# A change to a kernel

A Trainium2 kernel in Tile. Each change is traced through the code before it is run; then its result is given, and at the end why.

## The reference

~~~python
import jax, jax.numpy as jnp
from jax import lax
import numpy as np
D_MODEL = 1024
BATCH = 1
SEQ = 1024
DEPTH = 1
DEC_BATCH = 1
DEC_SEQ = 32
PAST_LEN = 512
CHUNK = 64
C_CONV = D_MODEL // 2
CONV_WIDTH = 31
N_HEADS = 8
HEAD_DIM = 64
D_ATTN = N_HEADS * HEAD_DIM
D_FF = 4 * D_MODEL
Q_BLOCK = 128
LN_EPS = 1e-5
ATTN_SCALE = HEAD_DIM ** -0.5
NEG_INF = -1e30
DN_ALPHA = (2 * DEPTH) ** 0.25
DN_BETA = (8 * DEPTH) ** -0.25
OFF_GLU = 0
OFF_Q = OFF_GLU + 2 * C_CONV
OFF_K = OFF_Q + D_ATTN
OFF_V = OFF_K + D_ATTN
OFF_F = OFF_V + D_ATTN
OFF_G = OFF_F + N_HEADS
D_IN = OFF_G + 2 * D_MODEL
kernel_name = "conformer_conv_fox_gated_hybrid_step"
def _layer_norm(x, g, b):
    xf = x.astype(jnp.float32)
    mu = jnp.mean(xf, axis=-1, keepdims=True)
    var = jnp.mean(jnp.square(xf - mu), axis=-1, keepdims=True)
    y = (xf - mu) * lax.rsqrt(var + LN_EPS) * g.astype(jnp.float32) + b.astype(jnp.float32)
    return y.astype(x.dtype)
def _in_proj(x, w_in, b_f):
    bsz, t, _ = x.shape
    p = jnp.einsum('btd,de->bte', x, w_in)
    u = p[..., OFF_GLU:OFF_GLU + C_CONV] * jax.nn.sigmoid(p[..., OFF_GLU + C_CONV:OFF_Q])
    q = p[..., OFF_Q:OFF_K].reshape(bsz, t, N_HEADS, HEAD_DIM)
    k = p[..., OFF_K:OFF_V].reshape(bsz, t, N_HEADS, HEAD_DIM)
    v = p[..., OFF_V:OFF_F].reshape(bsz, t, N_HEADS, HEAD_DIM)
    logf = jax.nn.log_sigmoid(p[..., OFF_F:OFF_G].astype(jnp.float32) + b_f.astype(jnp.float32))
    g_conv = jax.nn.sigmoid(p[..., OFF_G:OFF_G + D_MODEL])
    g_attn = jax.nn.sigmoid(p[..., OFF_G + D_MODEL:D_IN])
    return u, q, k, v, logf, g_conv, g_attn
def _conv_branch(u_ext, w_dw, b_dw, ln_g, ln_b, w_out):
    y = lax.conv_general_dilated(
        u_ext, w_dw[:, None, :].astype(u_ext.dtype), window_strides=(1,), padding='VALID',
        dimension_numbers=('NWC', 'WIO', 'NWC'), feature_group_count=C_CONV)
    y = jax.nn.silu(_layer_norm(y + b_dw, ln_g, ln_b))
    return jnp.einsum('btc,cd->btd', y, w_out)
def _fox_attend(q, k, v, cq, ck, q_pos, k_pos):
    s = jnp.einsum('bqhd,bkhd->bhqk', q, k).astype(jnp.float32) * ATTN_SCALE
    bias = jnp.swapaxes(cq, 1, 2)[:, :, :, None] - jnp.swapaxes(ck, 1, 2)[:, :, None, :]
    mask = k_pos[None, :] <= q_pos[:, None]
    s = jnp.where(mask, s + bias, NEG_INF)
    p = jax.nn.softmax(s, axis=-1)
    return jnp.einsum('bhqk,bkhd->bqhd', p.astype(v.dtype), v)
def _fox_prompt(q, k, v, logf):
    bsz, t = q.shape[:2]
    c = jnp.cumsum(logf, axis=1)
    k_pos = jnp.arange(t)
    def block(i):
        start = i * Q_BLOCK
        qb = lax.dynamic_slice_in_dim(q, start, Q_BLOCK, axis=1)
        cb = lax.dynamic_slice_in_dim(c, start, Q_BLOCK, axis=1)
        return _fox_attend(qb, k, v, cb, c, start + jnp.arange(Q_BLOCK), k_pos)
    o = lax.map(block, jnp.arange(t // Q_BLOCK))
    return jnp.moveaxis(o, 0, 1).reshape(bsz, t, D_ATTN)
def _fox_sample(q, k, v, logf, cache_k, cache_v, cache_logf):
    bsz, t = q.shape[:2]
    past = cache_k.shape[1]
    k_all = jnp.concatenate([cache_k, k], axis=1)
    v_all = jnp.concatenate([cache_v, v], axis=1)
    c = jnp.cumsum(jnp.concatenate([cache_logf.astype(jnp.float32), logf], axis=1), axis=1)
    o = _fox_attend(q, k_all, v_all, c[:, past:], c, past + jnp.arange(t), jnp.arange(past + t))
    return o.reshape(bsz, t, D_ATTN)
def _tail(x, y_conv, o_attn, g_conv, g_attn, w_attn_out, w_o, ln1_g, ln1_b, w_up, w_down, ln2_g, ln2_b):
    y_attn = jnp.einsum('bte,ed->btd', o_attn, w_attn_out)
    mix = jnp.einsum('btd,de->bte', g_conv * y_conv + g_attn * y_attn, w_o)
    x1 = _layer_norm(DN_ALPHA * x + mix, ln1_g, ln1_b)
    h = jnp.square(jax.nn.relu(jnp.einsum('btd,df->btf', x1, w_up)))
    return _layer_norm(DN_ALPHA * x1 + jnp.einsum('btf,fd->btd', h, w_down), ln2_g, ln2_b)
def setup_inputs(seed: int = 0) -> dict:
    key = jax.random.key(seed)
    ks = jax.random.split(key, 24)
    f32 = jnp.float32
    def nrm(k, shape, scale):
        return jax.random.normal(k, shape, f32) * scale
    return {
        "x_prompt": nrm(ks[0], (BATCH, SEQ, D_MODEL), 1.0),
        "x_sample": nrm(ks[1], (DEC_BATCH, DEC_SEQ, D_MODEL), 1.0),
        "cache_conv": nrm(ks[2], (DEPTH, DEC_BATCH, CONV_WIDTH - 1, C_CONV), 0.5),
        "cache_k": nrm(ks[3], (DEPTH, DEC_BATCH, PAST_LEN, N_HEADS, HEAD_DIM), 1.0),
        "cache_v": nrm(ks[4], (DEPTH, DEC_BATCH, PAST_LEN, N_HEADS, HEAD_DIM), 1.0),
        "cache_logf": jax.nn.log_sigmoid(3.0 + nrm(ks[5], (DEPTH, DEC_BATCH, PAST_LEN, N_HEADS), 1.0)),
        "w_in": nrm(ks[6], (DEPTH, D_MODEL, D_IN), D_MODEL ** -0.5),
        "b_f": 3.0 + nrm(ks[7], (DEPTH, N_HEADS), 0.5),
        "w_dw": nrm(ks[8], (DEPTH, CONV_WIDTH, C_CONV), CONV_WIDTH ** -0.5),
        "b_dw": nrm(ks[9], (DEPTH, C_CONV), 0.02),
        "ln_conv_g": 1.0 + nrm(ks[10], (DEPTH, C_CONV), 0.02),
        "ln_conv_b": nrm(ks[11], (DEPTH, C_CONV), 0.02),
        "w_conv_out": nrm(ks[12], (DEPTH, C_CONV, D_MODEL), C_CONV ** -0.5),
        "w_attn_out": nrm(ks[13], (DEPTH, D_ATTN, D_MODEL), D_ATTN ** -0.5),
        "w_o": nrm(ks[14], (DEPTH, D_MODEL, D_MODEL), DN_BETA * D_MODEL ** -0.5),
        "ln1_g": 1.0 + nrm(ks[15], (DEPTH, D_MODEL), 0.02),
        "ln1_b": nrm(ks[16], (DEPTH, D_MODEL), 0.02),
        "w_up": nrm(ks[17], (DEPTH, D_MODEL, D_FF), D_MODEL ** -0.5),
        "w_down": nrm(ks[18], (DEPTH, D_FF, D_MODEL), DN_BETA * D_FF ** -0.5),
        "ln2_g": 1.0 + nrm(ks[19], (DEPTH, D_MODEL), 0.02),
        "ln2_b": nrm(ks[20], (DEPTH, D_MODEL), 0.02),
    }
def reference(x_prompt, x_sample, cache_conv, cache_k, cache_v, cache_logf,
              w_in, b_f, w_dw, b_dw, ln_conv_g, ln_conv_b, w_conv_out, w_attn_out, w_o,
              ln1_g, ln1_b, w_up, w_down, ln2_g, ln2_b):
    xp, xs = x_prompt, x_sample
    conv_p, k_p, v_p, lf_p = [], [], [], []
    conv_s, k_s, v_s, lf_s = [], [], [], []
    hist = CONV_WIDTH - 1
    for l in range(DEPTH):
        u, q, k, v, logf, gc, ga = _in_proj(xp, w_in[l], b_f[l])
        u_ext = jnp.pad(u, ((0, 0), (hist, 0), (0, 0)))
        y_conv = _conv_branch(u_ext, w_dw[l], b_dw[l], ln_conv_g[l], ln_conv_b[l], w_conv_out[l])
        o_attn = _fox_prompt(q, k, v, logf)
        xp = _tail(xp, y_conv, o_attn, gc, ga, w_attn_out[l], w_o[l],
                   ln1_g[l], ln1_b[l], w_up[l], w_down[l], ln2_g[l], ln2_b[l])
        conv_p.append(u_ext[:, -hist:])
        k_p.append(k)
        v_p.append(v)
        lf_p.append(logf)
        u, q, k, v, logf, gc, ga = _in_proj(xs, w_in[l], b_f[l])
        u_ext = jnp.concatenate([cache_conv[l].astype(u.dtype), u], axis=1)
        y_conv = _conv_branch(u_ext, w_dw[l], b_dw[l], ln_conv_g[l], ln_conv_b[l], w_conv_out[l])
        o_attn = _fox_sample(q, k, v, logf, cache_k[l], cache_v[l], cache_logf[l])
        xs = _tail(xs, y_conv, o_attn, gc, ga, w_attn_out[l], w_o[l],
                   ln1_g[l], ln1_b[l], w_up[l], w_down[l], ln2_g[l], ln2_b[l])
        conv_s.append(u_ext[:, -hist:])
        k_s.append(k)
        v_s.append(v)
        lf_s.append(logf)
    return (xp, xs,
            jnp.stack(conv_p), jnp.stack(k_p), jnp.stack(v_p), jnp.stack(lf_p),
            jnp.stack(conv_s), jnp.stack(k_s), jnp.stack(v_s), jnp.stack(lf_s))
_drawn_inputs = setup_inputs
def setup_inputs(seed=0):
    import zlib
    import numpy as np
    out = dict(_drawn_inputs(seed))
    spreads = {}
    factors = {'cache_logf': 54.624,
     'b_dw': 8.0,
     'ln_conv_g': 23.718,
     'ln_conv_b': 24.564,
     'ln1_g': 2.745,
     'ln1_b': 2.741,
     'ln2_g': 8.194,
     'ln2_b': 8.374,
     'cache_k': 3.655}
    for name, (base, spread) in spreads.items():
        noise = np.random.default_rng([zlib.crc32(name.encode()), seed]).standard_normal(out[name].shape)
        drawn = base * np.exp(spread * noise) if base else spread * noise
        out[name] = __import__('jax').numpy.asarray(drawn.astype(out[name].dtype))
    for name, factor in factors.items():
        out[name] = (out[name] * factor).astype(out[name].dtype)
    return out
~~~

## The kernel

This version passes the check below. Parts that the changes do not touch are left out, as marked.

~~~python
from itertools import chain
from contextlib import ExitStack, contextmanager
import numpy as np
import concourse.bass as bass
from concourse import mybir
from concourse._compat import with_exitstack
F32 = mybir.dt.float32
F32R = mybir.dt.float32r
BF16 = mybir.dt.bfloat16
AF = mybir.ActivationFunctionType
ALU = mybir.AluOpType
AX = mybir.AxisListType
PSUM = bass.MemoryType.PSUM
P = 128
D = 1024
SEQ = 1024
DEC = 32
T = SEQ + DEC
NCH = 3
CH = T // NCH
# ... lines 21 to 26 left out
DH = 64
D_FF = 4096
EPS = 1e-5
ALPHA = 2.0 ** 0.25
BIG = 1e30
KD = D // P
# ... lines 33 to 37 left out
FB = 4
NFB = D_FF // P // FB
# ... lines 40 to 57 left out
RBIAS = 1000
KM = 3
PSUB = (0, 2)
SPOOL = (4, 5)
RSUB = (3, 4, 5, 6, 7)
RDVE = ((0, 1), (2,))
TAIL = (352, 352, 352)
CB = T // 4
NB = 4
# ... lines 67 to 73 stand in the diff
NMARGIN = 2000.0
PRM = {}
NPRM = 0
for _name, _w in (("w_dw", NJ * WID), ("b_dw", NJ), ("lcg", NJ), ("lcb", NJ), ("l1g", KD),
                  ("l1b", KD), ("l2g", KD), ("l2b", KD), ("bf", H)):
    PRM[_name] = NPRM
    NPRM += _w
class Issue:
    def __init__(self, nc):
        self.nc = nc
        self.t = dict.fromkeys(("pe", "act", "dve", "pool", "dma"), 0.0)
        self.at, self.free, self.last = {}, {}, {}
# ... lines 86 to 88 left out
    def run(self, eng, cost, outs, ins):
# ... lines 90 to 99 left out
        for o in outs + ins:
            self.last[o.tensor.name] = max(e, self.last.get(o.tensor.name, 0.0))
    @staticmethod
    def key(ap):
        n = ap.tensor.name
        return (n, ap.offset) if n.startswith(("acc", "ys")) else n
# ... lines 106 to 116 left out
    def service(self):
        self.always()
        groups = set()
        for s in list(self.background):
            if s[2] in groups:
                continue
            while s[1] is not None and self.due(s[1]) <= self.t["pe"]:
                s[1] = next(s[0], None)
            if s[1] is None:
                self.background.remove(s)
            else:
                groups.add(s[2])
    def add(self, gen, group):
        s = [gen, ("pe", 0), group]
        self.background.append(s)
        return s
    def finish(self, last):
        for s in list(self.background):
            if last in self.background and s[2] == last[2]:
                while s[1] is not None:
# ... lines 137 to 142 left out
    def drain(self):
        while self.background:
            s = min(self.background, key=lambda s: max(self.due(s[1]), self.t["dve"] + SLACK))
            s[1] = next(s[0], None)
            if s[1] is None:
                self.background.remove(s)
    def pick(self, n, bias=0.0):
        pool, dve = (max(self.t[e], self.t["pe"] - 500) for e in ("pool", "dve"))
        return "pool" if pool + n * 1.97 + 150 + bias < dve + n * 1.01 + 80 else "dve"
    def step(self, force=False):
        while self.filler:
            f = self.filler[0]
            if f[1] is not None and not force and self.due(f[1]) > self.t["pe"]:
                return False
            more = next(f[0], False)
            if more is False:
                self.filler.pop(0)
# ... lines 160 to 164 left out
    def fill(self, *need):
        while self.due(need) > self.t["pe"] and self.quota >= 1 and self.step():
            self.quota -= 1
    @staticmethod
    def size(ap):
        n = 1
        for d in ap.shape[1:]:
# ... lines 172 to 176 left out
    def dma(self, out, in_, queue=None):
        self.run("dma", max(450, Issue.size(out) * out.shape[0] * 4 / 360), [out], [in_])
        out, in_ = (t.bitcast(F32) if t.dtype == F32R else t for t in (out, in_))
        (queue or self.nc.sync).dma_start(out, in_)
    def mm(self, ps, w, x, start, stop):
        n = self.size(ps)
        self.run("pe", 122 if n == CB else max(107, n / 2.36) if x.dtype != F32 else max(430, n * 1.71), [ps], [w, x])
# ... lines 184 to 187 left out
    def act(self, out, in_, func, bias=None, **kw):
        aps = [] if bias is None else [bias]
        self.run("act", self.size(in_) * 0.81 + (62 if self.psum(in_) else 103) + 93 * len(aps),
                 [out] + [v for k, v in kw.items() if k == "accum_out"], [in_] + aps)
        if bias is not None:
            kw["bias"] = bias
        self.nc.scalar.activation(out, in_, func, **kw)
# ... lines 195 to 197 left out
    def tt(self, out, a, b, op, eng="dve"):
        n = self.size(out)
        self.run(eng, n * 1.01 + 80 if eng == "dve" else n * 1.97 + 150, [out], [a, b])
        (self.nc.vector if eng == "dve" else self.nc.gpsimd).tensor_tensor(out, a, b, op)
# ... lines 202 to 204 left out
    def stt(self, out, a, s, b, op0, op1):
        self.run("dve", self.size(out) * 1.01 + 140, [out], [a, b])
        self.nc.vector.scalar_tensor_tensor(out, a, s, b, op0, op1)
# ... lines 208 to 210 left out
class Slots:
    def __init__(self, issue, pool):
        self.issue, self.pool, self.used = issue, pool, {}
    def tile(self, shape, dtype, name, tag=None, bufs=1):
        if tag is None:
            return self.pool.tile(shape, dtype, name=name)
        t = self.pool.tile(shape, dtype, name=name, tag=tag, bufs=bufs)
        used = self.used.setdefault(tag, [])
        used.append(t.tensor.name)
        if len(used) > bufs:
            self.issue.free[used[-1]] = self.issue.last.get(used[-1 - bufs], 0.0) + 60
        return t
def col(t, k):
    return t[:, k * P:(k + 1) * P]
def f32(t):
    return t.bitcast(F32)
@with_exitstack
def hybrid_layer(ctx: ExitStack, tc, io):
    nc = tc.nc
    I = Issue(nc)
    dma, mm, act, cp, tt, ts, stt = I.dma, I.mm, I.act, I.cp, I.tt, I.ts, I.stt
    ADD, SUB, MUL, MAX, MIN = ALU.add, ALU.subtract, ALU.mult, ALU.max, ALU.min
# ... lines 233 to 236 left out
    ctx.enter_context(tc.manual_schedule(engines={mybir.EngineType.PE, mybir.EngineType.DVE, mybir.EngineType.Activation, mybir.EngineType.Pool}))
    const = ctx.enter_context(pool("const"))
    ring = ctx.enter_context(pool("ring"))
    chunks = [slice(c * CH, (c + 1) * CH) for c in range(NCH)]
    qk_s = {n: tc.dram_tile([H * DH, T], F32, name=f"{n}_s") for n in ("qh", "ql", "kh", "kl")}
    v_s = tc.dram_tile([H, P, NT, P], F32, name="v_s")
    vn_s = tc.dram_tile([H, DEC, P], F32, name="vn_s")
    c_s = tc.dram_tile([4, P, P], F32, name="c_s")
    g_s = tc.dram_tile([16, P, T], F32, name="g_s")
# ... lines 246 to 252 stand in the diff
    eps = const.tile([P, 1], F32, name="eps")
    nc.gpsimd.memset(eps, EPS)
    tiny = const.tile([P, 1], F32, name="tiny")
    act(tiny, eps, AF.Sigmoid)
    def par(name, j):
        return prm[:, PRM[name] + j:PRM[name] + j + 1]
    plan = [io["w_in"][m] for j in range(NJ) for m in (NJ + j, j)]
    plan += [io["w_v"][half, g] for half in range(2) for g in range(2)]
    plan += [io["w_in"][m + j] for j in range(4) for m in (8, 12)]
    plan += [io["w_in"][16 + m] for m in range(16)]
    plan += [io["w_y"][m] for m in range(KD)]
    NWO = len(plan)
    plan += [io["w_o"][m] for m in range(KD)]
# ... lines 266 to 268 left out
    plan += [io["w_down"][fb, og] for og in range(4) for fb in range(NFB - NKB)]
    held = dict(raw=0, parts=0)
    kept = {NWO + m: lambda m=m: [row(7 + m + n, f"{x}_wo{m}") for n, x in enumerate(("whi", "wlo"))] for m in range(1, KD, 2)}
    class Weights:
# ... lines 273 to 275 left out
        def load(self):
            i = len(self.raw)
            held["raw"] += 1
            self.raw.append(ring.tile([P, RW // 2], F32, tag="raw", bufs=RAWB, name=f"raw{i}"))
            w = plan[i // 2]
            n = w.shape[1] // 2
            dma(self.raw[i][:, :n], w[:, i % 2 * n:(i % 2 + 1) * n])
        def split(self):
# ... lines 284 to 291 left out
            n = plan[i // 2].shape[1] // 2
            hi, lo = (t[:, i % 2 * n:(i % 2 + 1) * n] for t in self.parts[-1])
            raw = self.raw[i][:, :n]
            act(hi, raw, AF.Copy)
            tt(lo, raw, f32(hi), SUB, self.engine)
            held["raw"] -= 1
        def ahead(self):
            while len(self.raw) < 2 * self.limit and held["raw"] < RAWB:
                self.load()
            while self.halves < len(self.raw) and I.ready(self.raw[self.halves]) <= I.t["pe"] and \
# ... lines 302 to 305 left out
        def take(self):
            self.ahead()
            i = self.taken
            while self.halves < 2 * i + 2:
# ... lines 310 to 318 left out
    class Sums:
# ... lines 320 to 323 left out
                t = ring.tile([P, RW // 2], F32, tag="raw", bufs=RAWB, name=f"sraw{u}_{i}")[:, :512]
                dma(t, self.units[u][i])
                self.raw[u, i] = t
        def total(self, name, u, a, b, op):
            t = self.pool.tile([P, 512], F32, tag="sum", bufs=4, name=f"{name}_{u}")
            tt(t, a, b, op)
            self.sums[name, u] = t
        def step(self):
# ... lines 332 to 334 left out
            if u < len(self.units):
                raw = [self.raw.get((u, i)) for i in range(4)]
                if o == 2:
                    self.total("s1", u, raw[1], raw[3], ADD)
                    self.total("s2", u, self.sums["s1", u], raw[0], SUB)
                if o == 4:
                    self.total("s3", u, raw[0], raw[1], SUB)
                    self.load(u + 1, 0)
                    self.load(u + 1, 1)
                if o == 5:
                    self.total("s4", u, raw[2], self.sums["s2", u], SUB)
# ... lines 346 to 351 left out
                act(self.parts[n + 5][0], self.src[n + 5], AF.Copy)
            if n + 4 in self.parts:
                hi, lo = self.parts[n + 4]
                tt(lo, self.src[n + 4], f32(hi), SUB)
                if (n + 4) % 7 == 6:
                    self.load((n + 4) // 7 + 1, 3)
            return self.parts.pop(n, None)
    W = Weights()
    units = [[io["w_up"][2 * p + i][:, j * 512:j * 512 + 512] for j in range(2) for i in range(2)] for p in PAIRS]
    units += [[io["w_ds"][b, g, :, i, j, :] for j in range(2) for i in range(2)] for b in range(NKB) for g in range(2)]
    S = Sums(units)
    I.always = W.ahead
    def mm3(ps, terms, late=False, low=False):
# ... lines 365 to 370 left out
        for s, (_, i, j) in enumerate(order):
# ... lines 372 to 377 left out
        for _ in mm3(ps, terms, late):
            I.service()
    xp = ctx.enter_context(pool("x"))
    def row(i, name, dtype=F32R):
        return xp.tile([P, T], dtype, tag=f"x{i}", bufs=1, name=name)
    xh = [row(k, f"xh{k}") for k in range(KD)]
    xl = [row(KD + k, f"xl{k}") for k in range(KD)]
    def on_x(w, c, rows=None):
        return [(col(w[0], k), col(w[1], k), xh[k][:, chunks[c]], xl[k][:, chunks[c]]) for k in range(KD)]
    def gates(tiles, banks, staging, tag, bufs, xh_read=None):
        for m in tiles:
            w = W.take()
            split = xh_read is not None and m == tiles[-1]
            parts = {}
            for c in range(NCH):
# ... lines 393 to 404 left out
                for last in steps:
                    if not last:
                        yield None
                g = staging.tile([P, CH], F32, tag=tag, bufs=bufs, name=f"gt{m}_{c}")
                act(g, ps, AF.Copy)
# ... lines 410 to 413 left out
    with pool("conv") as pv_, pool("a") as pa, pool("pa", space=PSUM) as psa:
        num = [0]
        def bank(name):
            num[0] += 1
            return psa.tile([P, 512], F32, tag="acc", bufs=8, name=f"ps_{name}_{num[0]}")
# ... lines 419 to 452 left out
        for _ in range(WARM):
# ... lines 454 to 621 left out
        for half in range(2):
            ws = [W.take() for g in range(2)]
            for t in range(9):
# ... lines 625 to 640 left out
                hs = slice(4 * half, 4 * half + 4)
# ... lines 642 to 668 left out
        for _ in gates(range(GA), bank, pa, "sig", 4):
# ... lines 670 to 690 left out
    with pool("b") as pb, pool("pb", space=PSUM) as psb:
# ... lines 692 to 703 left out
            return psb.tile([P, 512], F32, tag="acc", bufs=2, name="ps_" + name)
        def load_head(h, i):
            hr = slice(h * DH, (h + 1) * DH)
# ... lines 707 to 721 left out
        def load_cached(g, i):
# ... lines 723 to 725 left out
            hs, hr = slice(2 * g, 2 * g + 2), slice(2 * g * DH, 2 * (g + 1) * DH)
# ... lines 727 to 815 left out
        def fold(pv, n, tag, outs, parts=1, into=None):
# ... lines 817 to 978 left out
    cblocks = [slice(b * CB, (b + 1) * CB) for b in range(NB)]
# ... lines 980 to 995 left out
    def run_sum(cs, m, s, tag, eng="dve"):
# ... lines 997 to 1006 left out
    def squares(sq, t, total, nth, n, tag):
# ... lines 1008 to 1011 left out
        if m == 2:
            total = tmp("lnvar", 2, f"lnvar_{tag}")[:, :n]
# ... lines 1014 to 1020 left out
    def norm_out(cs, tag, s, emit, need=()):
        turned.append(False)
        return norm_steps(cs, tag, s, emit, [s, *need], len(turned) - 1)
    def norm_steps(cs, tag, s, emit, need, nth):
# ... lines 1025 to 1032 left out
        total, sq = None, []
# ... lines 1034 to 1036 left out
        for m, t in enumerate(tiles):
            e = I.pick(n, SBIAS) if tag >= MUS else "dve"
            tt(t, t, mus if e == "pool" else mu, SUB, e)
            total = squares(sq, t, total, nth, n, tag)
# ... lines 1041 to 1046 left out
        act(rstd, var, AF.Sqrt, bias=eps)
        I.recip(rstd, rstd)
        for m in range(KD):
            emit(m, rstd, tiles)
            turned[nth] = m == KD - 1
            yield ("dve", "act", LAG)
    with pool("ps1", space=PSUM) as bank_pool[0]:
        yo = [cbank("yo", "mu", 2)[:, :CB]]
        with pool("y") as py:
# ... lines 1056 to 1060 left out
            order = [(m, b) for m in range(KD) for b in range(NB)]
# ... lines 1062 to 1065 left out
            def y_part(b, m, cs):
                w = yw[m]
                return [(col(w[0], 4 * b + k), col(w[1], 4 * b + k), h[:, cs], l[:, cs])
                        for k, (h, l) in enumerate(zip(yr["so"[b] + "h"], yr["so"[b] + "l"]))]
            def split(y, m, b):
                hi, lo = mt[b].both(m)
                act(hi, y, AF.Copy)
                tt(lo, y, f32(hi), SUB)
            mt = {b: Big(f"m{b}", b) for b in ORDER}
            for n, (m, b) in enumerate(order):
                if b == 0 and 0 < m < KD - 2:
                    load_gates(m + 2, py, 2)
                while first and len(ahead) < (5 if n < YM * NB else 1):
                    fm, fb = first.pop(0)
                    if fm == len(yw):
                        yw.append(W.take())
                    ps = cbank("yc")[:, :CB]
                    dense(ps, y_part(0, fm, cblocks[fb]))
                    ahead.append(ps)
                ps = yo.pop() if yo else cbank("yo", "mu", 2)[:, :CB]
                dense(ps, y_part(1, m, cblocks[b]))
                prod = [g[:, cblocks[b]] for g in g_rows[m]]
                for g in prod:
                    act(g, g, AF.Sigmoid)
                tt(prod[0], yc[m][:, cblocks[b]] if m < YM else ahead.pop(0), prod[0], MUL)
                tt(prod[1], ps, prod[1], MUL)
                tt(prod[0], prod[0], prod[1], ADD)
                if merged:
                    split(*merged.pop())
# ... lines 1095 to 1097 left out
            split(*merged.pop())
        ctx_g.close()
        acc = [row(m, f"acc{m}", F32) for m in range(KD)]
# ... lines 1101 to 1103 left out
        with pool("l1") as ln_pool[0]:
            LNW, LNQ = CB, 2
            for n, m in enumerate(m for m in range(0, KD, 2) if m not in WO_AGAIN):
                kept[NWO + m] = lambda n=n, m=m: [ln_pool[0].tile([P, T], F32R, tag=f"d{n}", bufs=2, name=f"{x}_wo{m}") for x in ("whi", "wlo")]
            xrs = []
            xorder = [(m, b) for g in GROUPS for m in range(KD) for b in g]
            def load_x(i):
                if i < len(xorder):
                    m, b = xorder[i]
                    xrs.append(tmp("xr", 3, f"xr2_{i}"))
                    dma(xrs[-1], io["x"][m, :, cblocks[b]])
            tl, th = {}, {}
            step_b = const.tile([P, 4], F32, name="step_b")
            tt(step_b, prm[:, PRM["l1b"] + 4:PRM["l1b"] + 8], prm[:, PRM["l1b"]:PRM["l1b"] + 4], SUB)
            def combine():
                for n, i in enumerate((2, 1, 3, 4)):
                    tl[i] = [row(8 + 2 * n + k, f"tl{i}_{k}") for k in range(2)]
                t1, t2 = slice(0, 2 * CB), slice(2 * CB, T)
                late = []
                def second():
                    while late:
                        i, k, t, hi = late.pop(0)
                        tt(tl[i][k // 2][:, k % 2 * 2 * CB:(k % 2 + 1) * 2 * CB], t, f32(hi), SUB)
                def put(i, k, t, m, cs):
                    if m not in th:
                        th[m] = row(m, f"th{m}")
                    act(th[m][:, cs], t, AF.Copy)
                    late.append((i, k, t, th[m][:, cs]))
                for k in range(4):
                    a, b, bias = acc[k], acc[4 + k], par("l1b", 4 + k)
                    d3, d2 = (ln_pool[0].tile([P, T], F32, tag="d0", bufs=2, name=f"d{i}_{k}") for i in (3, 2))
                    (d3, d1), (d2, d4) = ((d[:, t1], d[:, t2]) for d in (d3, d2))
                    stt(d3, b[:, t2], step_b[:, k:k + 1], a[:, t2], ADD, SUB)
                    tt(d1, a[:, t2], a[:, t1], SUB)
                    yield
                    second()
# ... lines 1140 to 1142 left out
                    stt(d2, b[:, t2], bias, d1, ADD, SUB)
                    stt(d4, b[:, t1], bias, d2, ADD, SUB)
                    yield
                    second()
# ... lines 1147 to 1149 left out
                second()
# ... lines 1151 to 1155 left out
            for group in GROUPS:
                sums = {}
                for m in range(KD):
                    again = m in wk
                    w = wk[m] if again else W.take()
                    for b in group:
                        load_x(taken + 2)
                        taken += 1
                        ps = cbank("o")[:, :CB]
                        dense(ps, [(col(w[0], k), col(w[1], k), *mt[b].both(k)) for k in range(KD)])
                        stt(acc[m][:, cblocks[b]], xrs.pop(0), ALPHA, ps, MUL, ADD)
                        sums[b] = run_sum(cblocks[b], m, sums.get(b), f"n1_{b}")
# ... lines 1168 to 1171 left out
                for b in group:
                    xc = Big(f"x1_{b}", b)
                    xt[b] = xc
                    def emit(m, rstd, tiles, xc=xc, b=b):
                        stt(tiles[m], tiles[m], par("l1g", m), rstd, MUL, MUL)
                        for m in range(max(m - 1, 0), m if m < KD - 1 else KD):
                            t = tiles[m]
                            hi, lo = xc.both(m)
                            act(hi, t, AF.Identity, bias=par("l1b", m))
                            dma(x1_s[m, :, cblocks[b]], t)
                            stt(lo, t, par("l1b", m), f32(hi), ADD, SUB)
                    x1_norm[b] = (I.add(norm_out(cblocks[b], f"n1_{b}", sums[b], emit), f"n1_{b}"))
            ws, pending = [], []
            def rest():
                if pending:
                    r, f, b = pending.pop(0)
                    act(r, r, AF.Square)
                    sp = ln_pool[0].tile([P, 2, CB], F32R, tag="spp", bufs=2, name=f"spp{f}_{b}")
                    act(sp[:, 0, :], r, AF.Copy)
                    halves.append((sp, r, f, b))
# ... lines 1192 to 1194 left out
            def second_half():
                sp, r, f, b = halves.pop(0)
                tt(sp[:, 1, :], r, f32(sp[:, 0, :]), SUB)
                dma(hp_s[f][:, :, cblocks[b]], sp)
            order = [(f, b) for b in ORDER for f in range(4)] + [(f, b) for f in range(4, 2 * NPL) for b in ORDER]
            sums = combine()
            for n, (f, b) in enumerate(order):
                if len(ws) == f:
                    ws.append(W.take())
                I.finish(x1_norm[b])
                if n >= len(order) - NB:
                    for i in ((0, 1, 2, 3), (), (), ())[n - len(order)]:
                        S.load(0, i)
                    for _ in range((0, 1, 2, 2)[n - len(order)]):
                        S.step()
                ps = cbank("up")[:, :CB]
                dense(ps, [(col(ws[f][0], k), col(ws[f][1], k), *xt[b].both(k)) for k in range(KD)])
# ... lines 1212 to 1218 stand in the diff
                    for _ in range(2):
                        next(sums, None)
                if len(pending) > 1:
                    rest()
                if b == ORDER[-1]:
                    W.drop()
            for _ in sums:
                pass
            while pending:
# ... lines 1228 to 1235 left out
    def product(name, terms):
        ps = pair_bank(name)
        for s, half in enumerate(terms):
            out = ps[:, s, :CB]
            for n, (wh, wl, h, l) in enumerate(half):
# ... lines 1241 to 1243 left out
        return ps[:, :, :CB]
    def x_op(i):
        def get(s, k):
            t1, t2 = cblocks[s], cblocks[2 + s]
# ... lines 1248 to 1250 left out
            return {1: th[k][:, t2], 2: th[4 + k][:, t2], 3: th[k][:, t1], 4: th[4 + k][:, t1]}[n], tl[n][k // 2][:, (k % 2 * 2 + s) * CB:(k % 2 * 2 + s + 1) * CB]
        return get
    loaded, hs = {}, {}
    places = [("quad", 2 + n, 0) for n in range(2)] + [("quad", n, half) for half in range(2) for n in range(2)]
    places += [("quad", 2 + n, 1) for n in range(2)] + [("row",)] + [("own", n) for n in range(3)]
    def unit(name, i):
        kind, *at = places[i]
        if kind == "quad":
            return [quad(at[0], x, at[1], f"{name}_").rearrange("p k t -> p (k t)") for x in "hl"]
        if kind == "row":
            return [row(14 + n, f"{name}_{n}") for n in range(2)]
        where = pw if at[0] < 2 else pd
        return [where.tile([P, T], F32R, tag=f"own{at[0]}{n}", bufs=1, name=f"{name}_{n}") for n in range(2)]
    def load_h():
        n = len(loaded)
        if n < 7 * NKB:
            u = unit(f"hu{n}", n % 12)
            for s in range(2):
                dma(u[s], h_s[n // 7][n % 7][:, s].rearrange("p f h x -> p (f h x)"))
            loaded[n] = u
    def load_hs(f, i):
# ... lines 1272 to 1295 stand in the diff
        def hidden(name):
            return ph.tile([P, 2, CB], F32, tag="r", bufs=8, name=name)
        def parts(r, dst, name, order):
            sp = []
            def first():
                sp.append(ph.tile([P, 2, 2, CB], F32R, tag="sp", bufs=4, name=name))
                act(sp[0].rearrange(order)[:, 0], r, AF.Copy)
            def second():
                hi, lo = (sp[0].rearrange(order)[:, i] for i in range(2))
                tt(lo, r, f32(hi), SUB)
                dma(dst, sp[0] if order.startswith("p s") else sp[0].rearrange("p h s x -> p h (s x)"))
            return first, second
        def operands(name, rs, dst):
            r11, r12, r21, r22 = rs
            t3 = []
            def less(a, b):
                return lambda: tt(a, a, b, SUB)
            def third():
                t3.append(ph.tile([P, 2, CB], F32, tag="t3", bufs=1, name=f"t3_{name}"))
                tt(t3[0], r22, r12, SUB)
            def of(i, r):
                return parts(r, dst(i), f"sp{i}_{name}", "p s h x -> p h s x")
# ... lines 1318 to 1324 left out
        def square(r):
            act(r, r, AF.Relu)
            act(r, r, AF.Square)
        steps = []
        def go(i):
            now = steps.pop(0) if steps else []
# ... lines 1331 to 1339 left out
        for p in PAIRS:
            late = [] if len(steps) < 8 else steps.pop()
            r21 = hidden(f"r21_{p}")
            act(r21, go(0), AF.Copy)
# ... lines 1344 to 1360 left out
            rs, kb, fp = [r11, r12, r21, r22], p // 2 - (NFB - NKB), p % 2
            if kb >= 0:
                steps = operands(f"{p}", rs, lambda i, kb=kb, fp=fp: h_s[kb][i][:, :, fp])
            else:
                (a0, a1), (b0, b1), (c0, c1), (d0, d1) = [
                    parts(rs[q], hp_s[2 * p + q // 2][:, :, q % 2 * 2 * CB:(q % 2 + 1) * 2 * CB], f"spp{q}_{p}", "p h s x -> p h s x")
                    for q in (0, 3, 1, 2)]
                steps = [[a0], [b0, a1], [c0, b1], [d0, c1], [d1]]
        acc = [row(m, f"acc2_{m}", F32) for m in range(KD)]
        aux = [t[:, h * 2 * CB:(h + 1) * 2 * CB] for t in [row(8 + n, f"aux{n}", F32) for n in range(6)] for h in range(2)]
        half1, half2 = slice(0, 2 * CB), slice(2 * CB, T)
        def total(q, i):
            if i in (0, 2, 3):
# ... lines 1374 to 1393 stand in the diff
            tt(c11, c11, a1, ADD)
            tt(a6, a6, a1, ADD)
            yield
            tt(a5, a5, a6, ADD)
            tt(a6, a6, c22, ADD)
            yield
            tt(c21, c21, a6, ADD)
# ... lines 1401 to 1409 stand in the diff
        extra, wd, pw = iter(()), [], None
# ... lines 1411 to 1422 stand in the diff
                    if steps:
                        for f in steps.pop(0):
                            f()
                    elif pw is None:
                        ctx_h.close()
                        pw = ctx.enter_context(pool("w"))
                        w1 = [pw.tile([P, RW], F32R, name=f"w{x}1") for x in "hl"]
                        pd = ctx_d.enter_context(pool("d"))
                    u = loaded[7 * kb + i]
                    for n in range(2):
                        q = 2 * g + n
                        ps = product(f"d{i}", [[(col(wh, 2 * n + f), col(wl, 2 * n + f), u[s][:, 2 * f * CB:(2 * f + 1) * CB],
                                                 u[s][:, (2 * f + 1) * CB:(2 * f + 2) * CB]) for f in range(2)] for s in range(2)])
                        v = total(q, i).rearrange("p (s x) -> p s x", s=2)
                        if kb == 0:
                            act(v, ps, AF.Copy)
                        else:
# ... lines 1440 to 1452 stand in the diff
                        W.limit = NPLAN + (1, 1.5, 1.5, 2, 3, 4, 4)[i]
                        W.ahead()
        for _ in range(4):
# ... lines 1456 to 1462 stand in the diff
    ctx_s.close()
    bank_pool[0] = ctx.enter_context(pool("ps3", space=PSUM))
    ln_pool[0] = ctx.enter_context(pool("l2"))
    LNW, LNQ = max(TAIL), 3
    W.limit = len(plan)
    def output(cs, new=False):
        n = cs.stop - cs.start
        if new:
            out = [row(8 + k, f"out{k}", F32)[:, :2 * n].rearrange("p (k t) -> p k t", k=2) for k in range(4)]
        def emit(m, rstd, tiles):
# ... lines 1473 to 1475 left out
            if e == "dve" and I.t["act"] > I.t["dve"]:
                stt(t, t, par("l2g", m), rstd, MUL, MUL)
                ts(o, t, par("l2b", m), None, ADD)
            else:
                tt(t, t, rstd, MUL, e)
                act(o, t, AF.Identity, bias=par("l2b", m), scale=par("l2g", m))
# ... lines 1482 to 1487 left out
    tail = [slice(a, b) for a, b in zip(ends, ends[1:])]
    def down_terms(m, cs):
        while len(wd) <= 2 * (m // 2) + 1:
            wd.append(W.take())
        return [(col(w[0], 2 * i + m % 2), col(w[1], 2 * i + m % 2), hs[4 * f + i][0][:, cs], hs[4 * f + i][1][:, cs])
                for f, w in enumerate(wd[2 * (m // 2):2 * (m // 2) + 2]) for i in range(FB)]
    def down_first(cs, tiles):
        ps = [cbank("dn")[:, :cs.stop - cs.start] for _ in range(tiles)]
        parts = [mm3(p, down_terms(m, cs)) for m, p in enumerate(ps)]
# ... lines 1497 to 1504 left out
    for i, cs in enumerate(tail):
# ... lines 1506 to 1515 left out
        for m in range(KD):
            ps = more(m)
            a = acc[m][:, cs]
            tt(a, ps, a, ADD)
            s = run_sum(cs, m, s, f"n2_{i}", I.pick(n, RBIAS))
        I.add(norm_out(cs, f"n2_{i}", s, output(cs), [acc[KD - 1][:, cs]]), f"n2_{i}")
    n, tag = cs.stop - cs.start, "n2_last"
    tiles = [a[:, cs] for a in acc]
# ... lines 1524 to 1526 left out
    def both(m):
        nonlocal var
        if m:
            tt(tiles[m], held_ps.pop(m), tiles[m], ADD)
        if 0 < m < KD - 1:
            tt(s, s, tiles[m], ADD, "pool" if m in SPOOL else "dve")
        var = squares(sq, tiles[m], var, nth, n, tag)
    for m in range(KD):
        held_ps[m] = more(m)
        if m == 0:
            tt(tiles[0], held_ps.pop(0), tiles[0], ADD)
            mu = cbank("mu_last", "mu", 2)[:, :n]
            part = spare("lnpart")
        if m == KM:
            mean(mu, [tiles[0]])
            act(part, mu, AF.Copy, scale=float(KD))
            for k in range(KD):
                tt(tiles[k], tiles[k], part, SUB, "dve" if k in PSUB else "pool")
# ... lines 1545 to 1553 left out
    both(KD - 1)
# ... lines 1555 to 1559 left out
    act(rest, md, AF.Copy)
    act(rest2, md, AF.Square)
    for m in RSUB:
        tt(tiles[m], tiles[m], rest, SUB, "pool")
    early, late = RDVE
    for m in early:
        tt(tiles[m], tiles[m], md, SUB)
    tt(rest2, ps, rest2, SUB)
    rstd = tmp("lnrstd", 2, "rstd_last")[:, :n]
    act(rstd, rest2, AF.Sqrt, bias=eps)
    for m in late:
        tt(tiles[m], tiles[m], md, SUB)
    I.recip(rstd, rstd)
    emit = output(cs, True)
    for m in range(KD):
        emit(m, rstd, tiles)
_OUTS = [("y", (KD, P, T)), ("conv_p", (P, NJ, HIST)), ("conv_d", (P, NJ, HIST)), ("k", (H * DH, T)),
         ("v", (T, H * DH)), ("logf", (P, 9, H))]
def _laid_out(inputs):
    a = {n: np.asarray(v) for n, v in inputs.items()}
    c = np.ascontiguousarray
    def tiles(w):
        k, n = w.shape
        return c(w.reshape(k // P, P, n // P, P).transpose(2, 1, 0, 3).reshape(n // P, P, k))
    def per(v):
        return v.reshape(-1, P).T
# ... lines 1586 to 1588 left out
    r["x"] = c(np.concatenate([a["x_prompt"][0], a["x_sample"][0]], 0).T.reshape(KD, P, T))
# ... lines 1590 to 1595 left out
    r["w_ds"] = c(a["w_down"][0].reshape(8, 2, 2, P, 2, 2, 2, P).transpose(0, 4, 3, 6, 2, 5, 1, 7)[NFB - NKB:].reshape(NKB, 2, P, 2, 2, 512))
    r["w_down"] = c(a["w_down"][0].reshape(8, FB, P, 4, 256).transpose(0, 3, 2, 1, 4).reshape(8, 4, P, 1024)[:NFB - NKB])
# ... lines 1598 to 1612 left out
def kernel(**inputs):
# ... lines 1614 to 1618 left out
    for name, a in _laid_out(inputs).items():
        arrays[f"in_{name}_dram"] = a
        io[name] = nc.dram_tensor(f"in_{name}_dram", a.shape, F32, kind="ExternalInput").ap()
    for name, shape in _OUTS:
        io[name] = nc.dram_tensor(f"out_{name}_dram", shape, F32, kind="ExternalOutput").ap()
# ... lines 1624 to 1639 left out
~~~

## The check

Each version is built for the chip and then run in the instruction-level simulator with its race detector on. The run must end, and the outputs must be finite and agree with the reference within bounds. A version can fail by a data race, a semaphore race, a deadlock, NaN or inf, wrong values, a read of memory that it has not written, or a refusal by the build. The simulator fills memory that was never written with NaN and refuses most reads of bytes that still belong to an earlier tile. Tile gives a tile its slot at its first write; tiles of one tag take their slots in the order in which the code first writes them, while other ready work may be reordered; a deadlock over slots is found when the kernel is built.

## Change 1, to the kernel above

~~~diff
--- before.py
+++ after.py
@@ -67,7 +67,7 @@
 GROUPS = ((0, 2), (1,), (3,))
 ORDER = (0, 2, 1, 3)
 NPL = 3
-NLATE = 4
+NLATE = 2
 WO_AGAIN = (0, 6)
 PAIRS = (*range(4, 15), 3, 15)
 NKB = 6
@@ -246,7 +246,8 @@
     s_s = [tc.dram_tile([NJ, P, T], F32, name=f"s{i}_s") for i in range(2)]
     x1_s = tc.dram_tile([KD, P, T], F32, name="x1_s")
     h_s = [[tc.dram_tile([P, 2, 2, 2, CB], F32, name=f"h{b}_{i}_s") for i in range(7)] for b in range(NKB)]
-    hp_s = [tc.dram_tile([P, T] if i < NLATE else [P, 2, T], F32, name=f"hp{i}_s") for i in range(4 * (NFB - NKB))]
+    hp_s = [tc.dram_tile([P, 2, T], F32, name=f"hp{i}_s") for i in range(4 * (NFB - NKB))]
+    hr_s = [tc.dram_tile([P, T], F32, name=f"hr{i}_s") for i in range(NLATE)]
     o_s = [tc.dram_tile([H * DH, T], F32, name=f"o{i}_s") for i in range(2)]
     ident = const.tile([P, P], F32, name="ident")
     prm = const.tile([P, NPRM], F32, name="prm")
@@ -1212,7 +1213,7 @@
                 r = tmp("rp", 5, f"r{f}_{b}")
                 act(r, ps, AF.Relu)
                 if f < NLATE:
-                    dma(hp_s[f][:, cblocks[b]], r)
+                    dma(hr_s[f][:, cblocks[b]], r)
                 else:
                     pending.append((r, f, b))
                 if n >= 12:
@@ -1272,24 +1273,6 @@
         hs[f] = unit(f"hs{f}", i)
         for n in range(2):
             dma(hs[f][n], hp_s[f][:, n, :])
-    def late_hs():
-        last = []
-        for f in range(NLATE):
-            hs[f] = unit(f"hs{f}", 6 + f)
-            parts = [[t[:, n * 2 * CB:(n + 1) * 2 * CB] for t in hs[f]] for n in range(2)]
-            raw = [pd.tile([P, 2 * CB], F32, tag="x1r", bufs=2, name=f"hr{f}_{n}") for n in range(2)]
-            if last:
-                tt(*last.pop(), SUB)
-            for n in range(2):
-                dma(raw[n], hp_s[f][:, n * 2 * CB:(n + 1) * 2 * CB])
-            yield
-            for n in range(2):
-                act(raw[n], raw[n], AF.Square)
-                act(parts[n][0], raw[n], AF.Copy)
-            tt(parts[0][1], raw[0], f32(parts[0][0]), SUB)
-            last.append((parts[1][1], raw[1], f32(parts[1][0])))
-            yield
-        tt(*last.pop(), SUB)
     with pool("ps2", space=PSUM) as psd:
         ctx_h, ctx_d = ExitStack(), ExitStack()
         ph = ctx_h.enter_context(pool("h"))
@@ -1374,20 +1357,43 @@
                 return aux[3 * q + (0, None, 1, 2)[i]]
             return {1: acc[2 * q][:, half1], 5: acc[2 * q][:, half2], 6: acc[2 * q + 1][:, half1],
                     4: acc[2 * q + 1][:, half2]}[i]
-        def x1_half(m, cs):
-            t = pd.tile([P, 2 * CB], F32, tag="x1r", bufs=2, name=f"x1r{m}_{cs.start}")
-            dma(t, x1_s[m, :, cs])
-            return t
-        def residual():
-            for m in range(KD):
-                for cs in (half1,) if m % 2 else (half1, half2):
-                    t = x1_half(m, cs)
-                    yield
-                    yield
-                    act(t, t, AF.Identity, bias=par("l1b", m))
-                    yield
-                    stt(acc[m][:, cs], t, ALPHA, acc[m][:, cs], MUL, ADD)
-                    yield
+        def between():
+            def add(m, t, out, off):
+                stt(out, t, ALPHA, out, MUL, ADD)
+                if off is not None:
+                    stt(off, t, -ALPHA, off, MUL, ADD)
+            def first_part(f, cs, t):
+                sp = pd.tile([P, 2, CB], F32R, tag="hsp", bufs=1, name=f"hsp{f}_{cs.start}")
+                act(t, t, AF.Square)
+                act(sp[:, 0, :], t, AF.Copy)
+                return sp
+            def second_part(f, cs, t, sp):
+                tt(sp[:, 1, :], t, f32(sp[:, 0, :]), SUB)
+                dma(hp_s[f][:, :, cs], sp)
+            items = []
+            for q in range(4):
+                c11, c12, c21, a5 = (total(q, i) for i in (1, 5, 6, 3))
+                for m, cs, out, off in ((2 * q, half1, c11, None), (2 * q + 1, half1, c21, None), (2 * q + 1, half2, a5, c12),
+                                        (2 * q, half2, c12, None)):
+                    items.append((x1_s[m, :, cs], lambda t, m=m: act(t, t, AF.Identity, bias=par("l1b", m)),
+                                  lambda t, _, m=m, out=out, off=off: add(m, t, out, off)))
+            for f in range(NLATE):
+                for cs in cblocks:
+                    items.append((hr_s[f][:, cs], lambda t, f=f, cs=cs: first_part(f, cs, t),
+                                  lambda t, sp, f=f, cs=cs: second_part(f, cs, t, sp)))
+            before = None
+            for n, item in enumerate([*items, None]):
+                t = None
+                if item:
+                    t = pd.tile([P, 2 * CB], F32, tag="x1r", bufs=2, name=f"x1r{n}")[:, :item[0].shape[-1]]
+                    dma(t, item[0])
+                if before:
+                    made = before[1][1](before[0])
+                yield
+                if before:
+                    before[1][2](before[0], made)
+                yield
+                before = (t, item)
         def combined(q):
             c11, c12, c21, c22 = total(q, 1), total(q, 5), total(q, 6), total(q, 4)
             a1, a6, a5 = (total(q, i) for i in (0, 2, 3))
@@ -1401,9 +1407,6 @@
             tt(c22, c22, a5, ADD)
             yield
             tt(c12, c12, a5, ADD)
-            x = x1s.pop(q)
-            act(x, x, AF.Identity, bias=par("l1b", 2 * q + 1))
-            stt(c22, x, ALPHA, c22, MUL, ADD)
         kept[NPLAN + 1] = lambda: w1
         for n in range(3):
             kept[NPLAN + 3 + 2 * n] = lambda n=n: unit(f"wk{n}", 3 + n)
@@ -1411,12 +1414,11 @@
         pair_bank("skip")
         for kb in range(NKB):
             if kb == 1:
-                extra = residual()
+                extra = between()
             for g in range(2):
                 end = kb == NKB - 1 and g == 1
                 if end:
                     extra = chain(combined(0), combined(1))
-                    x1s = {q: x1_half(2 * q + 1, half2) for q in range(2)}
                 for i in range(7):
                     wh, wl = S.step()
                     next(extra, None)
@@ -1440,13 +1442,8 @@
                             tt(v, ps, v, ADD)
                     if g == 1 or kb == 0 and i == 0:
                         load_h()
-                    if (kb, g, i) == (NKB - 2, 1, 3):
-                        extra = chain(extra, late_hs())
-                    if (kb, g, i) == (NKB - 1, 0, 6):
-                        for _ in extra:
-                            pass
-                        for f in range(NLATE, 5):
-                            load_hs(f, 6 + f)
+                    if kb == NKB - 1 and g == 0 and 0 < i < 6:
+                        load_hs(i - 1, 5 + i)
                     if end:
                         if 0 < i < 4:
                             load_hs(4 + i, i - 1)
@@ -1456,7 +1453,6 @@
             wd.append(W.take())
         for _ in extra:
             pass
-        x1s.update({q: x1_half(2 * q + 1, half2) for q in (2, 3)})
         for _ in chain(combined(2), combined(3)):
             pass
         ctx_d.close()
~~~

### Trace

**Step 1. Hunks in order.**
- `NLATE` 4 → 2: selects which f values store raw relu rows.
- DRAM: every `hp_s[i]` (8 of them) becomes [P, 2, T], and new `hr_s[0..1]` are [P, T].
- Up loop: f < 2 goes to `hr_s[f]`; f = 2, 3 now enter `pending`, with tags "rp" (5) and "spp" (2).
- `late_hs` is removed, with its use of "x1r" and units 6 to 9.
- `residual` and `x1_half` are replaced by `between`, with "x1r" (2) and a new pd tag "hsp" (1, [P, 2, CB]).
- `combined` loses its residual tail and `x1s` goes.
- `extra = between()` at kb 1.
- `load_hs(i - 1, 5 + i)` runs at kb 5, g 0, i 1..5; the forced drain at (5, 0, 6) goes.

**Step 2. Who writes each `hp_s` before `load_hs` reads it?** The order list covers f 0..5. f = 4, 5 take `pending` as before, f = 2, 3 take it now, and `second_half` writes `hp_s[f][:, :, cblocks[b]]`, shape [P, 2, 264], matching `sp`. f = 6, 7 come from p = 3: kb = 1 − 2 = −1, so `hp_s[2 * p + q // 2]`. That leaves f = 0, 1: `second_part` writes `hp_s[f][:, :, cs]` for all four `cblocks`, from `hr_s[f][:, cs]`, which the up loop wrote for every b. All eight have a writer; timing is taken in Step 4.

**Step 3. Do "rp" and "spp" survive the new pending pattern?** First trips: n = 0, 1 go raw; n = 2 appends; n = 3 appends and `len(pending) > 1` runs `rest` on n = 2's tile. n = 4, 5 are raw and leave pending at one. n = 6 appends, `rest` takes n = 3's tile; n = 7 takes n = 6's.

Lines 1192 to 1194, which decide when `second_half` is called, are left out. `rest` writes a new `sp` before that point and "spp" has two slots, so in the passing sequence of consecutive `rest` calls likely at most one older half is open. With one open, n = 2's second half falls in the `rest` at n = 6, before "rp" tile 7. n = 3's falls at n = 7, before tile 8. n = 6's falls at n = 10, before tile 11; n = 7's at n = 11, before tile 12. Each release precedes, in program order, the write of the tile five later, with the tightest margin one trip.

From n = 16 onwards f = 4, 5 run as before; the tail loop `while pending` still ends the list.

**Step 4. Does `between` finish in time?** Items: 4 q × 4 = 16, plus 2 × 4 = 8, so 24, plus the `None` trip: 25 trips of two yields. The last `second_part` (item 23) runs after yield 49, thus on the 50th `next`. One `next(extra, None)` runs per i, from kb 1: 14 per kb. Calls 43 to 49 are kb 4, g 0; call 50 is kb 4, g 1, i 0; call 51 exhausts it. The first `load_hs(0, 6)` is at kb 5, g 0, i 1, call 58. So `hp_s[0]` and `hp_s[1]` are traced as written first, and replacing `extra` at kb 5, g 1 drops nothing. The removed drain has nothing left to drain. Tile orders the DRAM write and read through the tracked `hp_s` tile.

**Step 5. Does `pd` exist at the first `next`?** `pd` is made when `steps` runs out in kb 0. The old `residual` also called `pd.tile` on its first `next`, at the same kb 1, g 0, i 0. The moment is identical.

**Step 6. Slots inside `between`.** Trip 0: tile 0 is loaded, nothing processed. Trip 1: tile 1 is loaded, tile 0 goes through act, yield, stt. Trip 2: tile 2 takes tile 0's slot, whose last reader was in trip 1. Trip 16 loads an `hr_s` block into `[:, :264]` while item 15, the last residual, is processed. Trip 24 loads nothing and handles item 23. "hsp" with one slot: trip 17 writes, subtracts and issues the store; trip 18's ACT write waits for that store. The store waits only on work issued earlier, such as the VectorE subtract, so no cycle forms; the wait costs time only. `made` is unset only in trip 0, where `before` is None.

**Step 7. Is the moved residual algebraically right?** Write the products as P0..P6. `combined` gives c11 = P1 + P0, c21 = P6 + P2 + P0 + P4, and a5 becomes P3 + P2 + P0, added to both c22 (P4) and c12 (P5). The residual of m = 2q+1, half2 goes to a5 with +ALPHA and to c12 with −ALPHA, so c22 receives it and c12 cancels. It does not enter a6, because `tt(a5, a5, a6, ADD)` writes a5 only. m = 2q half1 and half2 go straight to c11 and c12, and m = 2q+1 half1 to c21. Every (m, half) occurs once, and `combined` no longer adds the odd half2 again. Cancellation costs an fp32 rounding only.

Could a product overwrite it? `act(v, ps, AF.Copy)` runs at kb 0 only; from kb 1 it is `tt(v, ps, v, ADD)`. `combined(0)` and `combined(1)` start at kb 5, g 1, after g 0 added its last products; 2 and 3 follow the loops.

**Step 8. Units 6 to 10.** f = i − 1 and index 5 + i = 6 + f, as in the removed calls. The last hidden units there are n = 30..34, i.e. kb 4, i 2..6, last read in kb 4, g 1. The loads begin in kb 5, so every earlier reader is already in program order. Index 11 holds n = 35, needed at kb 5, g 1, and is not touched. f = 5..7 still use 0..2, loaded after their last reads.

**Step 9. Operands, shapes and space.** `stt(off, t, -ALPHA, off, MUL, ADD)` is SBUF fp32, [P, 528] on all sides. `second_part` mirrors `second_half`; `dma` bitcasts F32R to F32 before issue, so no casting DMA arises. The raw rows are already relu'd, and `AF.Square` completes them once.

"hsp" adds 2 × 264 × 4 = 2112 bytes per partition to pool d. The other pools' sizes (RW, RAWB and more) are left out, so the total cannot be formed; the growth is small.

**Step 10. Weighing.** Nothing followed to a failure. The residual risks are the 2112 bytes in an unseen total, and the left-out lines that time `second_half`. The riskiest new access is the load of `hp_s[0]` at call 58; it is closed by the yield count, with `dma(hp_s[f][:, :, cs], sp)` last traced at call 50. The forecast is that the version will pass.

Verdict before the run: it passes the check (chance of passing: 80 in 100).

### Result

The version passed the check. It also gave the right result on a Trainium2 chip.

## Why change 1 passed

A near version produced NaN or inf:

~~~text
NonfiniteError: hp0_s_118 has 135168 nan elements, 100%
~~~

From that version to this one:

~~~diff
--- before.py
+++ after.py
@@ -68,5 +68,5 @@
 ORDER = (0, 2, 1, 3)
 NPL = 3
-NLATE = 4
+NLATE = 2
 WO_AGAIN = (0, 6)
 PAIRS = (*range(4, 15), 3, 15)
@@ -1274,24 +1274,4 @@
         for n in range(2):
             dma(hs[f][n], hp_s[f][:, n, :])
-    def late_hs():
-        last = []
-        def second():
-            while last:
-                sp, raw, dst = last.pop()
-                tt(sp[:, 1, :], raw, f32(sp[:, 0, :]), SUB)
-                dma(dst, sp)
-        for f in range(NLATE):
-            for cs in (slice(0, 2 * CB), slice(2 * CB, T)):
-                raw = pd.tile([P, 2 * CB], F32, tag="x1r", bufs=2, name=f"hr{f}_{cs.start}")
-                dma(raw, hr_s[f][:, cs])
-                yield
-                yield
-                act(raw, raw, AF.Square)
-                sp = pd.tile([P, 2, 2 * CB], F32R, tag="hsp", bufs=2, name=f"hsp{f}_{cs.start}")
-                act(sp[:, 0, :], raw, AF.Copy)
-                second()
-                last.append((sp, raw, hp_s[f][:, :, cs]))
-                yield
-        second()
     with pool("ps2", space=PSUM) as psd:
         ctx_h, ctx_d = ExitStack(), ExitStack()
@@ -1378,22 +1358,41 @@
             return {1: acc[2 * q][:, half1], 5: acc[2 * q][:, half2], 6: acc[2 * q + 1][:, half1],
                     4: acc[2 * q + 1][:, half2]}[i]
-        def x1_half(m, cs):
-            t = pd.tile([P, 2 * CB], F32, tag="x1r", bufs=2, name=f"x1r{m}_{cs.start}")
-            dma(t, x1_s[m, :, cs])
-            return t
-        def residual():
+        def between():
+            def add(m, t, out, off):
+                stt(out, t, ALPHA, out, MUL, ADD)
+                if off is not None:
+                    stt(off, t, -ALPHA, off, MUL, ADD)
+            def first_part(f, cs, t):
+                sp = pd.tile([P, 2, CB], F32R, tag="hsp", bufs=1, name=f"hsp{f}_{cs.start}")
+                act(t, t, AF.Square)
+                act(sp[:, 0, :], t, AF.Copy)
+                return sp
+            def second_part(f, cs, t, sp):
+                tt(sp[:, 1, :], t, f32(sp[:, 0, :]), SUB)
+                dma(hp_s[f][:, :, cs], sp)
+            items = []
             for q in range(4):
-                c11, c12, c21, a5 = total(q, 1), total(q, 5), total(q, 6), total(q, 3)
+                c11, c12, c21, a5 = (total(q, i) for i in (1, 5, 6, 3))
                 for m, cs, out, off in ((2 * q, half1, c11, None), (2 * q + 1, half1, c21, None), (2 * q + 1, half2, a5, c12),
                                         (2 * q, half2, c12, None)):
-                    t = x1_half(m, cs)
-                    yield
-                    yield
-                    act(t, t, AF.Identity, bias=par("l1b", m))
-                    yield
-                    stt(out, t, ALPHA, out, MUL, ADD)
-                    if off is not None:
-                        stt(off, t, -ALPHA, off, MUL, ADD)
-                    yield
+                    items.append((x1_s[m, :, cs], lambda t, m=m: act(t, t, AF.Identity, bias=par("l1b", m)),
+                                  lambda t, _, m=m, out=out, off=off: add(m, t, out, off)))
+            for f in range(NLATE):
+                for cs in cblocks:
+                    items.append((hr_s[f][:, cs], lambda t, f=f, cs=cs: first_part(f, cs, t),
+                                  lambda t, sp, f=f, cs=cs: second_part(f, cs, t, sp)))
+            before = None
+            for n, item in enumerate([*items, None]):
+                t = None
+                if item:
+                    t = pd.tile([P, 2 * CB], F32, tag="x1r", bufs=2, name=f"x1r{n}")[:, :item[0].shape[-1]]
+                    dma(t, item[0])
+                if before:
+                    made = before[1][1](before[0])
+                yield
+                if before:
+                    before[1][2](before[0], made)
+                yield
+                before = (t, item)
         def combined(q):
             c11, c12, c21, c22 = total(q, 1), total(q, 5), total(q, 6), total(q, 4)
@@ -1416,5 +1415,5 @@
         for kb in range(NKB):
             if kb == 1:
-                extra = chain(residual(), late_hs())
+                extra = between()
             for g in range(2):
                 end = kb == NKB - 1 and g == 1
~~~

The weakest point is time. `between()` must write `hp_s[0]` and `hp_s[1]` before `load_hs(i - 1, 5 + i)` reads them, and nothing drains the generator any more. There is one `next(extra, None)` per `i`, 14 per `kb` from `kb == 1`. Each trip of `between` costs two yields and handles one item while the next loads. With `NLATE = 2` there are 16 + 8 = 24 items, so the last `dma(hp_s[f][:, :, cs], sp)` is issued on call 50. The first `load_hs` falls on call 58.

The near version ran `chain(residual(), late_hs())`. Its `residual` yields four times per item, 64 for 16 items, but only 63 calls come before `extra = chain(combined(0), combined(1))` replaces it. `late_hs` therefore never starts, and `hp_s[0]` has no writer. The message fits: 135168 = 128 × 1056 is one `hp_s[f][:, n, :]` load, 100% NaN. That `load_hs` is the reader is likely; the message names only the tensor.

The last residual add, due on call 64, was dropped too. That the write comes before the read here, and never comes in the near version, follows from the code's call count; the NaN fill comes from the check.

The trace in hindsight. The forecast was right. Step 4 decided it: 25 trips, the last store on call 50, the first load on call 58, and nothing left when `extra` is replaced; all of these recount. Step 7's algebra also recounts: `c22` gains the odd second half through `a5`, and `c12` cancels it. Step 3 inferred the timing of `second_half` from the two "spp" slots because the lines that call it are left out, and Step 9 could not form the space total. The pass settles both doubts for this version, and the chip run agrees.

To carry over. When work is moved into a generator advanced once per loop trip, count its yields against the calls available before the first reader and before the variable holding it is reassigned, especially where a forced drain has been removed.
